# A change to a kernel

A Trainium2 kernel in Tile for eight cores. Each change is traced through the code before it is run; then its result is given, and at the end why.

## The inputs

From the reference program:

~~~python
D_MODEL = 1024
BATCH = 1
SEQ = 512
DEPTH = 1
HEAD_DIM = 64
N_MOBA_HEADS = 6
N_SB_HEADS = 6
N_MEM_HEADS = 4
MOBA_WIDTH = N_MOBA_HEADS * HEAD_DIM
SB_WIDTH = N_SB_HEADS * HEAD_DIM
MEM_WIDTH = N_MEM_HEADS * HEAD_DIM
N_MEM = 256
MOBA_BLOCK = 256
MOBA_TOPK = 3
MOBA_QCHUNK = 64
SB_QBLOCK = 128
N_BUCKETS = 32
MAX_DISTANCE = 128
N_GROUPS = 4
EXPERTS_PER_GROUP = 8
N_EXPERTS = N_GROUPS * EXPERTS_PER_GROUP
EXPERT_TOPK = 2
D_EXPERT = 512
MOE_BLOCK = 256
N_BRANCH = 3
PROJ_WIDTH = 3 * MOBA_WIDTH + 3 * SB_WIDTH + MEM_WIDTH + N_BRANCH * D_MODEL
DEEPNORM_ALPHA = (2.0 * DEPTH) ** 0.25
DEEPNORM_BETA = (8.0 * DEPTH) ** -0.25
LN_EPS = 1e-5
NEG = -1e30
kernel_name = "hybrid_moba_stickbreak_memxattn_hiermoe_deepnorm"
_drawn_inputs = setup_float32
def setup_float32(seed: int = 0) -> dict:
    key = jax.random.key(0)
    ks = jax.random.split(key, 20)
    f32 = jnp.float32
    L, D = DEPTH, D_MODEL
    def nrm(k, shape, scale):
        return jax.random.normal(k, shape, f32) * scale
    return {
        "x": nrm(ks[0], (BATCH, SEQ, D), 1.0),
        "mem": nrm(ks[1], (BATCH, N_MEM, D), 1.0),
        "w_in": nrm(ks[2], (L, D, PROJ_WIDTH), D ** -0.5),
        "w_mem_kv": nrm(ks[3], (L, D, 2 * MEM_WIDTH), D ** -0.5),
        "rel_bias": nrm(ks[4], (N_BUCKETS, N_MOBA_HEADS), 0.5),
        "w_br_moba": nrm(ks[5], (L, MOBA_WIDTH, D), MOBA_WIDTH ** -0.5),
        "w_br_sb": nrm(ks[6], (L, SB_WIDTH, D), SB_WIDTH ** -0.5),
        "w_br_mem": nrm(ks[7], (L, MEM_WIDTH, D), MEM_WIDTH ** -0.5),
        "w_out": nrm(ks[8], (L, D, D), D ** -0.5 * DEEPNORM_BETA),
        "ln1_g": 1.0 + nrm(ks[9], (L, D), 0.02),
        "ln1_b": nrm(ks[10], (L, D), 0.02),
        "w_router_group": nrm(ks[11], (L, D, N_GROUPS), D ** -0.5),
        "b_router_group": nrm(ks[12], (L, N_GROUPS), 0.01),
        "w_router_expert": nrm(ks[13], (L, D, N_EXPERTS), D ** -0.5),
        "b_router_expert": nrm(ks[14], (L, N_EXPERTS), 0.01),
        "w_gate": nrm(ks[15], (L, N_EXPERTS, D, D_EXPERT), D ** -0.5),
        "w_up": nrm(ks[16], (L, N_EXPERTS, D, D_EXPERT), D ** -0.5),
        "w_down": nrm(ks[17], (L, N_EXPERTS, D_EXPERT, D), D_EXPERT ** -0.5 * DEEPNORM_BETA),
        "ln2_g": 1.0 + nrm(ks[18], (L, D), 0.02),
        "ln2_b": nrm(ks[19], (L, D), 0.02),
    }
def setup_float32(seed=0):
    import zlib
    import numpy as np
    out = dict(_drawn_inputs(seed))
    spreads = {}
    factors = {'b_router_group': 7.592, 'b_router_expert': 7.561, 'ln2_g': 2.913, 'ln2_b': 2.842}
    for name, (base, spread) in spreads.items():
        noise = np.random.default_rng([zlib.crc32(name.encode()), seed]).standard_normal(out[name].shape)
        drawn = base * np.exp(spread * noise) if base else spread * noise
        out[name] = __import__('jax').numpy.asarray(drawn.astype(out[name].dtype))
    for name, factor in factors.items():
        out[name] = (out[name] * factor).astype(out[name].dtype)
    return out
def setup_inputs():
    return {k: jnp.asarray(v).astype(jnp.bfloat16) for k, v in setup_float32(0).items()}
~~~

## The kernel

This version passes the check below. Parts that the changes do not touch are left out, as marked.

~~~python
import math
from contextlib import ExitStack
import numpy as np
import ml_dtypes
from concourse import mybir
import concourse.bass as bass
from concourse.libnrt import PhysicalAddress, get_dma_mask_from_physical, logical_to_physical_core_id
ds = bass.ds
BF = mybir.dt.bfloat16
F32 = mybir.dt.float32
U32 = mybir.dt.uint32
ALU = mybir.AluOpType
ACT = mybir.ActivationFunctionType
AX = mybir.AxisListType
ALPHA = 2.0 ** 0.25
EPS = 1e-5
NEG = -1e30
C = 64
GROUPS = [list(range(8))]
def input_shard_spec():
    ax = ("core_a", "core_b", "hbm")
    return {
        "w_gate": (None, ax, None, None),
        "w_up": (None, ax, None, None),
        "w_down": (None, ax, None, None),
    }
def _bucket(rel):
    rel = np.maximum(rel, 0)
    relf = np.maximum(rel, 1).astype(np.float32)
    large = 16 + (np.log(relf / np.float32(16)) / np.float32(math.log(8.0)) * np.float32(16)).astype(np.int32)
    return np.where(rel < 16, rel, np.minimum(large, 31))
def _onehot():
    m = np.arange(384)
    rel = m - 127
    oh = np.zeros((33, 384))
    oh[_bucket(rel), m] = (rel >= 0).astype(np.float32)
    oh[31, :] -= 1.0
    oh[32, :] = rel < 0
    return oh.astype(ml_dtypes.bfloat16)
def kernel(tc, ins, outs):
    nc = tc.nc
    oh_d = nc.inline_tensor(_onehot(), name="const_oh")
    with tc.sbuf_pool(name="wt", bufs=1) as wp, tc.psum_pool(name="ps", bufs=7) as pp, \
# ... lines 44 to 46 left out
        sp = es.enter_context(tc.sbuf_pool(name="early", bufs=1))
        def ps(name):
            return pp.tile([128, 512], F32, name=name, tag="ps")
        def psb(name):
            return pp.tile([128, 1024], BF, name=name, tag="ps")
        def after(ins, earlier):
            tc.add_manual_dep(ins.ins, earlier.ins.name,
                              mybir.DependencyInfo(mybir.DependencyClass.NoSync, mybir.DependencyReason.DATA), reason="order")
        def table(name, earlier):
            after(nc.scalar.preload_act_table_set(name), earlier)
        pid = nc.sync.partition_id()
# ... lines 58 to 62 left out
        dum = wp.tile([128, 512], BF, name="dum")
        nc.vector.memset(dum[:], 0.0)
        wps = wpp.tile([128, 512], F32, name="wps")
        def keep_busy(n, w=512, after=None):
            for _ in range(n):
                m = tc.keep_in_program_order(nc.tensor.matmul(wps[:, 0:w], dum[:, 0:128], dum[:, 0:w], start=True, stop=True))
                if after is not None:
                    tc.add_manual_dep(m.ins, after.ins.name,
                                      mybir.DependencyInfo(mybir.DependencyClass.Sync, mybir.DependencyReason.DATA), reason="paced")
                    after = None
        keep_busy(6)
        ca = wp.tile([128, 4, 128], BF, name="ca")
        cg = wp.tile([128, 2, 128], BF, name="cg")
        nc.gpsimd.memset(cg[:, 0, :], 1.0)
        IDN, ANT, NT, NEGM = (ca[:, i, :] for i in range(4))
        ONE, NO = cg[:, 0, :], cg[:, 1, :]
        cb = wp.tile([128, 224], BF, name="cb")
        US = cb[:, 0:128]
        IOT = cb[:, 128:192]
        IO32 = cb[0:64, 128:160]
        COLG = cb[0:64, 192:224]
        selh = wp.tile([2, 128], BF, name="selh")
        SELH = selh[:]
        def select(out, src, step, base, cm, op, fill=0.0):
            nc.gpsimd.affine_select(out=out, in_=src, pattern=[[step, 128]], compare_op=op, fill=fill, base=base, channel_multiplier=cm)
# ... lines 88 to 90 left out
        x = sp.tile([128, 4, 1024], BF, name="x", tag="x")
# ... lines 92 to 94 left out
        W = sp.tile([128, 8, 3, 2, 64], BF, name="W")
        WM = sp.tile([128, 8, 4, 64], BF, name="WM")
        rb = wp.tile([33, 1], BF, name="rb")
        nc.vector.memset(rb[32:33, :], NEG)
        oh = wp.tile([33, 384], BF, name="oh")
        BAND = wp.tile([128, 240], BF, name="band")
        PAIR = wp.tile([128, 128], F32, name="pair")
        IDF = wp.tile([128, 128], F32, name="idf")
        lnr = wp.tile([2, 4, 512], BF, name="lnr")
        WRe = wp.tile([128, 2, 4, 32], BF, name="WRe")
        WRg = wp.tile([128, 2, 4, 4], BF, name="WRg")
        gb = wp.tile([128, 2, 2, 4], BF, name="gb")
        BRb = wp.tile([1, 40], BF, name="BRb")
        nc.gpsimd.memset(BRb[:], NEG)
        EPSC = wp.tile([128, 1], F32, name="epsc")[:]
# ... lines 110 to 118 left out
        def few(n):
            for _ in range(min(n, len(small))):
                o, i = small.pop(0)
                nc.sync.dma_start(out=o, in_=i)
        def head_w(t, b):
            o = b * 1152 + t * 384
            nc.sync.dma_start(out=W[:, :, t, b, :],
                              in_=win[:, ds(hab * 64 + o, 64)].rearrange("(k p) c -> p k c", p=128))
# ... lines 127 to 134 left out
        mem = sp.tile([128, 2, 1024], BF, name="mem")
# ... lines 136 to 145 left out
        WG = sp.tile([128, 8, 384], BF, name="WG")
# ... lines 147 to 149 left out
        WBR = sp.tile([128, 8, 512], BF, name="WBR")
        wchain = []
        wq = []
        def wdma(out, in_):
            wq.append((out, in_))
        def release(n, after=None):
            for _ in range(min(n, len(wq))):
# ... lines 157 to 159 left out
                if after is not None:
                    tc.add_manual_dep(d.ins, after.ins.name, dep, reason="weight stream stage")
                    after = None
                if wchain:
                    tc.add_manual_dep(d.ins, wchain[-1].ins.name,
                                      mybir.DependencyInfo(mybir.DependencyClass.NoSync, mybir.DependencyReason.DATA),
                                      reason="weight stream order")
                if len(wchain) >= 4:
                    tc.add_manual_dep(d.ins, wchain[-4].ins.name, dep, reason="weight stream depth")
# ... lines 169 to 173 left out
        WO = sp.tile([128, 4, 1024], BF, name="WO")
        for q in range(4):
            wdma(WO[:, q, :], ins["w_out"][0, ds(hp + q * 128, 128), :])
        EW = []
        def load_expert(pool, e):
            g = pool.tile([128, 8, 512], BF, name=f"wg{e}")
            u = pool.tile([128, 8, 512], BF, name=f"wu{e}")
            d = pool.tile([128, 4, 1024], BF, name=f"wd{e}")
# ... lines 182 to 212 left out
        xT = sp.tile([128, 8, 512], BF, name="xT")
# ... lines 214 to 220 left out
        xo = sp.tile([128, 8, 4, 16], BF, name="xo")
# ... lines 222 to 228 left out
        nc.gpsimd.iota(IOT, pattern=[[1, 64]], base=0, channel_multiplier=0, allow_small_or_imprecise_dtypes=True)
        nc.gpsimd.iota(COLG, pattern=[[1, 4], [0, 8]], base=0, channel_multiplier=0, allow_small_or_imprecise_dtypes=True)
# ... lines 231 to 236 left out
        brow = sp.tile([1, 384], BF, name="brow")
        nc.vector.tensor_copy(brow[:], br_ps[0:1, 0:384])
        H = sp.tile([128, 256], BF, name="H")
        bv = brow[:, 0:256]
        nc.scalar.dma_start(out=H[:], in_=bass.AP(bv.tensor, bv.offset, [list(bv.ap[0]), [1, 128], [1, 256]]))
        qT = sp.tile([128, 512], BF, name="qT")
        kTa = sp.tile([128, 512], BF, name="kTa")
        kTb = sp.tile([128, 512], BF, name="kTb")
        V = sp.tile([128, 4, 2, 64], BF, name="V")
        Vm = sp.tile([128, 2, 64], BF, name="Vm")
        qm = sp.tile([128, 512], BF, name="qm")
        km = sp.tile([128, 256], BF, name="km")
# ... lines 249 to 260 left out
        def vproj(j):
            for k in range(8):
                nc.tensor.matmul(pv[:, j * 128:(j + 1) * 128], xT[:, k, j * 128:(j + 1) * 128],
                                 W[:, k, 2].rearrange("p a c -> p (a c)"), start=(k == 0), stop=(k == 7))
        vproj(0)
        zps = {}
        SPm = sp.tile([128, 4, 512], BF, name="SPm")
        AP = sp.tile([128, 2, 4, 512], BF, name="AP", tag="x")
# ... lines 269 to 280 left out
        def gate(b):
            p = ps("g")
            for k in range(8):
                nc.tensor.matmul(p[:], WG[:, k, b * 128:(b + 1) * 128], xT[:, k, :], start=(k == 0), stop=(k == 7))
            last = nc.scalar.activation(GT[:, b, :, :].rearrange("p s (j t) -> p j s t", j=4),
                                        p[:].rearrange("p (j s t) -> p j s t", j=4, s=8), ACT.Tanh, scale=0.5)
            return last
        GT = sp.tile([128, 3, 8, 64], BF, name="GT")
        mx = sp.tile([128, 4], F32, name="mx")
        nmx = sp.tile([128, 4], F32, name="nmx")
        rs = sp.tile([128, 4], F32, name="rs")
        def moba_scores(qc):
            w = 128 * (qc + 1)
            s = ps("s")
            nc.tensor.matmul(s[:, 0:w], qT[:, qc * 128:(qc + 1) * 128], kTa[:, 0:w], start=True, stop=False)
            k0 = max(0, qc - 1)
            for kc in range(k0, qc + 1):
                nc.tensor.matmul(s[:, kc * 128:(kc + 1) * 128], H[:, (qc - kc) * 128:(qc - kc + 1) * 128], ANT,
                                 start=False, stop=(kc == qc))
            nc.vector.reduce_max(mx[:, qc:qc + 1], s[:, 0:w], axis=AX.X)
            nc.vector.tensor_scalar(nmx[:, qc:qc + 1], mx[:, qc:qc + 1], -1.0, None, op0=ALU.mult)
            nc.scalar.activation(Pa[:, qc, 0:w], s[:, 0:w], ACT.Exp, bias=nmx[:, qc:qc + 1], accum_out=rs[:, qc:qc + 1])
        def sb_sum(kc):
            w = 512 - 128 * kc
            z = zps[kc]
            for k2 in range(3, kc, -1):
                nc.tensor.matmul(z[:, (k2 - kc) * 128:w], NO, SPm[:, k2, 0:512 - 128 * k2], start=False, stop=False, skip_group_check=True)
            nc.tensor.matmul(z[:, 0:w], NT, SPm[:, kc, 0:w], start=False, stop=True, skip_group_check=True)
            nc.scalar.activation(AT[:, kc, 0:w], z[:, 0:w], ACT.Exp)
# ... lines 310 to 317 left out
        mT = sp.tile([128, 8, 256], BF, name="mT")
# ... lines 319 to 341 left out
        Yn = sp.tile([128, 4, 192], BF, name="Yn")
# ... lines 343 to 348 left out
        mm = sp.tile([128, 4], F32, name="mm")
        nmm = sp.tile([128, 4], F32, name="nmm")
        ms = sp.tile([128, 4], F32, name="ms")
        Pm = sp.tile([128, 4, 256], BF, name="Pm")
# ... lines 353 to 363 left out
        PTa = sp.tile([128, 4, 512], BF, name="PTa")
# ... lines 365 to 383 left out
        ra = sp.tile([128, 4], F32, name="ra")
# ... lines 385 to 387 left out
        PTm = sp.tile([128, 4, 2, 128], BF, name="PTm")
        t = psb("ptm")
        for qc in range(4):
            for kc in range(2):
                nc.tensor.transpose(t[:, (2 * qc + kc) * 128:(2 * qc + kc + 1) * 128], Pm[:, qc, kc * 128:(kc + 1) * 128], IDN)
        nc.vector.tensor_copy(PTm[:].rearrange("p a b c -> p (a b c)"), t[:])
        gate(1)
# ... lines 395 to 399 left out
        rm = sp.tile([128, 4], F32, name="rm")
        nc.vector.reciprocal(rm[:], ms[:])
        ymi = nc.vector.tensor_tensor(Yn[:, :, 128:192], ym[:, 0:256].rearrange("p (j c) -> p j c", j=4),
                                rm[:].unsqueeze(2).to_broadcast([128, 4, 64]), op=ALU.mult)
        release(2, ymi)
        last_tanh = gate(2)
        Gr = sp.tile([128, 3, 4, 128], BF, name="Gr")
        Yr = sp.tile([128, 3, 8, 64], BF, name="Yr")
        PMs = sp.tile([128, 2, 256], F32, name="PMs")
        PR = sp.tile([128, 2, 256], F32, name="PR")
        def cores(arm):
            base = arm.logical - arm.logical % 8
            return arm.logical % 8, [logical_to_physical_core_id(base + q, arm.node_id_4) for q in range(8)]
        def masks(phys, q):
            m = [get_dma_mask_from_physical(phys[q], d) for d in phys]
            far = min(m, key=lambda v: bin(v).count("1"))
            return [v if v == far else v & ~far or v for v in m]
        def send(cc, arm, phys, sem, pieces, whole=False):
            q = arm.logical % 8
            m = [get_dma_mask_from_physical(phys[q], d) for d in phys] if whole else masks(phys, q)
            groups = {}
            for S, a, b in pieces:
                dst = PhysicalAddress.from_phys(phys[S], node_id=arm.node_id_4)
                groups.setdefault(m[S], []).append(([a], [bass.Dst(b, rid=dst.rid, pnc=dst.pnc, write_sem=sem.sem)]))
            cc.remote_dma_fused([bass.RemoteDMATransfer(dma_engine_mask=k, pieces=v) for k, v in groups.items()])
        def lanes(phys, q, r):
            return bin(masks(phys, q)[r]).count("1")
        mixcc = es_mix.enter_context(tc.collective(replica_groups=GROUPS, shared_outs=[Gr[:], Yr[:], PR[:]], sems=5))
        for arm in tc.SwitchCoreId([mybir.EngineType.Pool], n=128):
            r, phys = cores(arm)
            def send_y(t3, sem):
                send(mixcc, arm, phys, sem, [(S, Yn[T * 16:T * 16 + 16, j, t3 * 64:t3 * 64 + 64],
                                              Yr[w * 64 + j * 16:w * 64 + j * 16 + 16, t3, r, :])
                                             for S in range(8) for w, T in ((0, S ^ 1), (1, S)) for j in range(4)])
            def send_g(b):
                g = 3 * r + b
                send(mixcc, arm, phys, mixcc.sems[2], [(S, GT[:, b, T, :], Gr[:, g // 8, g % 4, w * 64:w * 64 + 64])
                                                       for S in range(g % 8 // 4, 8, 2) for w, T in ((0, S ^ 1), (1, S))])
# ... lines 438 to 446 left out
            mixcc.wait_inc(mixcc.sems[2], sum(lanes(phys, g // 3, r) for g in range(24) if g % 8 // 4 == r % 2), acquire=[Gr[:]])
        pace = tc.keep_in_program_order(nc.tensor.matmul(wps[:], dum[:, 0:128], dum[:], start=True, stop=True))
        release(7, pace)
        table("natural_log_exp_and_others", last_tanh)
        LN = wp.tile([128, 4, 512], BF, name="LN")
        def ln_rows(i, later=None):
            p = ps("lnp")
            nc.tensor.matmul(p[:], SELH, lnr[:, i, :], start=True, stop=True)
            c = nc.scalar.copy(LN[:, i, :], p[:])
            if later is not None:
                after(c, later)
        yT = sp.tile([128, 8, 128], BF, name="yT")
        tp = [psb("ytp0"), psb("ytp1")]
        for i in range(8):
            b = i // 3
            tc.keep_in_program_order(nc.tensor.transpose(
                tp[i // 4][:, i % 4 * 128:i % 4 * 128 + 128],
                Yr[:, b, 2 * (i - 3 * b):2 * (i - 3 * b) + 2, :].rearrange("p a c -> p (a c)"), IDN))
        for i in range(2):
            nc.vector.tensor_scalar(yT[:, 4 * i:4 * i + 4], tp[i][:, 0:512].rearrange("p (i t) -> p i t", i=4), 0.5 / ALPHA, None,
                                    op0=ALU.mult)
        brp = []
        for i0, i1 in ((0, 3), (3, 6), (6, 8)):
# ... lines 470 to 476 left out
        WRb = sp.tile([128, 8, 40], BF, name="WRb")
        nc.gpsimd.memset(WRb[:], 0.0)
        nc.gpsimd.tensor_copy(WRb[:, :, 0:4], WRg[:].rearrange("p h k c -> p (h k) c"))
        nc.gpsimd.tensor_copy(WRb[:, :, 8:40], WRe[:].rearrange("p h k c -> p (h k) c"))
        WRx = wp.tile([128, 8, 40], F32, name="WRx")
        gcb = sp.tile([128, 2, 8, 64], BF, name="gcb")
        gbv = gb[:].rearrange("p i h k -> p i (h k)")
        nc.gpsimd.tensor_tensor(WRx[:], WRb[:], gbv[:, 0].unsqueeze(2).to_broadcast([128, 8, 40]), op=ALU.mult)
        for i in range(2):
            nc.gpsimd.tensor_copy(gcb[:, i], gbv[:, i].unsqueeze(2).to_broadcast([128, 8, 64]))
        p = ps("s12")
        nc.tensor.matmul(p[0:64, 40:80], ONE[0:1, 0:64], BRb[:], start=True, stop=False)
        for k in range(8):
            nc.tensor.matmul(p[0:64, 40:80], gcb[:, 1, k, :], WRb[:, k, :], start=False, stop=(k == 7))
        for k in range(8):
            nc.tensor.matmul(p[0:64, 0:40], gcb[:, 0, k, :], WRb[:, k, :], start=(k == 0), stop=(k == 7))
        S12 = wp.tile([64, 80], F32, name="S12")
        nc.scalar.copy(S12[:], p[0:64, 0:80])
        mg = sp.tile([128, 2, 4, 64], BF, name="mg")
        tb = sp.tile([128, 3, 2, 4, 64], BF, name="tb")
        Gv = Gr[:].rearrange("p b c (w t) -> p b w c t", w=2)
        def gated(b, w):
            tc.keep_in_program_order(nc.vector.scalar_tensor_tensor(
                tb[:, b, w], Gv[:, b, w], 1.0, brp[b][:, w], op0=ALU.add, op1=ALU.mult))
        def gsum(o, i0, i1):
            tc.keep_in_program_order(nc.vector.tensor_tensor(o, i0, i1, op=ALU.add))
        for w in range(2):
            gated(0, w)
# ... lines 505 to 508 left out
        def half_mix(w, mix, first):
            for c in range(4):
                for q in range(2):
                    for h in range(2):
                        o = h * 512 + q * 256
                        nc.tensor.matmul(mix[q][h * 64:(h + 1) * 64, 0:256], mg[:, w, c, :], WO[:, c, o:o + 256],
                                         start=(first and c == 0), stop=(c == 3), skip_group_check=True)
        mix = [ps("mix0"), ps("mix1")]
        for q in range(2):
            for h in range(2):
                for i in range(2):
                    nc.tensor.matmul(mix[q][h * 64:(h + 1) * 64, i * 128:i * 128 + 128],
                                     xo[:, h * 4 + q * 2 + i].rearrange("p j t -> p (j t)"), IDN, start=(i == 0), stop=False,
                                     skip_group_check=True)
        pm = [ps("pm0"), ps("pm1")]
        half_mix(0, pm, True)
        for q in range(2):
            pmi = nc.scalar.copy(PMs[:, q], pm[q][:, 0:256])
            if q == 0:
                pm0 = pmi
        ln_rows(0, pmi)
        ln_rows(1, pmi)
        half_mix(1, mix, False)
        for arm in tc.SwitchCoreId([mybir.EngineType.Pool], n=128):
            r, phys = cores(arm)
            for q in range(2):
                send(mixcc, arm, phys, mixcc.sems[3 + q], [(r ^ 1, PMs[:, q], PR[:, q])], whole=True)
            for q in range(2):
                mixcc.wait_inc(mixcc.sems[3 + q], bin(get_dma_mask_from_physical(phys[r ^ 1], phys[r])).count("1"), acquire=[PR[:, q]])
        es_mix.close()
        release(7, pm0)
        bsum = wp.tile([128, 16], F32, name="bsum")
        nc.vector.reduce_sum(bsum[:], IDF[:].rearrange("p (b c) -> p c b", b=8), axis=AX.X)
        nc.vector.tensor_copy(BAND[:, 112:128], bsum[:])
        nc.gpsimd.tensor_tensor(PAIR[:, 0:64], IDF[:, 0:64], IDF[:, 64:128], op=ALU.add)
        nc.gpsimd.tensor_scalar(PAIR[:, 64:128], PAIR[:, 0:64], 1.0 / 1024, None, op0=ALU.mult)
        nc.gpsimd.tensor_copy(PAIR[:, 0:64], PAIR[:, 64:128])
        def ln_finish(sps):
            mo = wp.tile([128, 4], F32, name="mo", bufs=2)
            nc.vector.tensor_scalar(mo[:, 2:3], sps[:, 0:1], sps[:, 0:1], sps[:, 1:2], op0=ALU.mult, op1=ALU.subtract)
            tc.keep_in_program_order(nc.scalar.activation(mo[:, 2:3], mo[:, 2:3], ACT.Ln, scale=-1.0, bias=EPSC))
            nc.scalar.activation(mo[:, 3:4], mo[:, 2:3], ACT.Exp, scale=-0.5)
            return mo, sps[:, 0:1]
        mxs = wp.tile([128, 2, 256], F32, name="mxs")
        def ln_pair(m4):
            sps = ps("sps")
            for c in range(2):
                tc.keep_in_program_order(nc.tensor.matmul(sps[:, 0:2], PAIR[:], m4[:, c, :], start=(c == 0), stop=(c == 1)))
            return sps
        m4 = wp.tile([128, 2, 2], F32, name="m4", bufs=2)
        sq = wp.tile([128, 2, 256], F32, name="sq")
        mxf = mxs[:].rearrange("p q d -> p (q d)")
        for q in range(2):
            nc.vector.tensor_tensor_reduce(mxs[:, q], mix[q][:, 0:256], PR[:, q], 1.0, 0.0, op0=ALU.add, op1=ALU.add, accum_out=m4[:, q, 0:1])
            nc.scalar.activation(sq[:, q], mxs[:, q], ACT.Square, accum_out=m4[:, q, 1:2])
        rp = [ps("rp0"), ps("rp1")]
        for k in range(4):
            tc.keep_in_program_order(nc.tensor.transpose(rp[k // 2][:, (k % 2) * 128:(k % 2 + 1) * 128], mxf[:, k:512:4], IDF[:]))
        sps = ln_pair(m4)
        es.close()
        es = ExitStack()
        sp = es.enter_context(tc.sbuf_pool(name="late", bufs=1, reuse_waits="tile"))
        load_expert(sp, 3)
        rT = sp.tile([128, 4, 128], F32, name="rT")
# ... lines 573 to 579 left out
        x1b = sp.tile([128, 512], BF, name="x1b")
        x1l = sp.tile([128, 512], BF, name="x1l")
        mo, mean = ln_finish(sps)
        xr = sp.tile([128, 512], F32, name="xr")
        x1 = sp.tile([128, 512], F32, name="x1")
        L = sp.tile([64, 40], F32, name="L")
        ed0 = sp.tile([64, 1], F32, name="nr")[:]
        g8 = sp.tile([64, 8], F32, name="g8")
        gi8 = sp.tile([64, 8], U32, name="gi8")
        inorder = tc.keep_in_program_order
        inorder(nc.vector.scalar_tensor_tensor(xr[:], mxf, mean, LN[:, 0, :], op0=ALU.subtract, op1=ALU.mult))
        inorder(nc.vector.tensor_scalar(ed0, mo[0:64, 3:4], -1.0, None, op0=ALU.mult))
        inorder(nc.vector.scalar_tensor_tensor(x1b[:], xr[:], mo[:, 3:4], LN[:, 1, :], op0=ALU.mult, op1=ALU.add))
        inorder(nc.vector.scalar_tensor_tensor(L[:], S12[:, 0:40], mean[0:64], lg[0:64, 0:40], op0=ALU.mult, op1=ALU.subtract))
        inorder(nc.vector.scalar_tensor_tensor(L[:], L[:], ed0, S12[:, 40:80], op0=ALU.mult, op1=ALU.add))
        ev = inorder(nc.vector.max(g8[:], L[:, 0:8]))
        keep_busy(3, after=ev)
        inorder(nc.vector.max_index(gi8[:], g8[:], L[:, 0:8]))
        gf = sp.tile([64, 1], F32, name="gf")
        inorder(nc.vector.tensor_copy(gf[:], gi8[:, 0:1]))
        gd = sp.tile([64, 4], F32, name="gd")
        ge = sp.tile([64, 4], F32, name="ge")
        gs = sp.tile([64, 1], F32, name="gs")
        Lm = sp.tile([64, 32], F32, name="Lm")
        inorder(nc.vector.tensor_scalar(Lm[:], COLG, gf[:], NEG, op0=ALU.not_equal, op1=ALU.mult))
        inorder(nc.vector.tensor_scalar(gd[:], L[:, 0:4], g8[:, 0:1], None, op0=ALU.subtract))
        nc.scalar.activation(ge[:], gd[:], ACT.Exp, accum_out=gs[:])
        inorder(nc.vector.tensor_tensor(Lm[:], Lm[:], L[:, 8:40], op=ALU.add))
        e8 = sp.tile([64, 8], F32, name="e8")
        ei8 = sp.tile([64, 8], U32, name="ei8")
        ev = nc.vector.max(e8[:], Lm[:])
        keep_busy(4, after=ev)
        nc.vector.max_index(ei8[:], e8[:], Lm[:])
        ef = sp.tile([64, 2], F32, name="ef")
        ed = sp.tile([64, 4], F32, name="ed")
        nc.vector.tensor_tensor(ed[:, 0:1], e8[:, 1:2], e8[:, 0:1], op=ALU.subtract)
        last_exp = nc.scalar.activation(ed[:, 1:2], ed[:, 0:1], ACT.Exp)
        H1 = sp.tile([64, 32], F32, name="H1")
        H2 = sp.tile([64, 32], F32, name="H2")
        nc.vector.tensor_copy(ef[:], ei8[:, 0:2])
        nc.vector.tensor_scalar(H1[:], IO32, ef[:, 0:1], None, op0=ALU.is_equal)
        nc.vector.tensor_scalar(H2[:], IO32, ef[:, 1:2], None, op0=ALU.is_equal)
        h2i = nc.vector.scalar_tensor_tensor(ed[:, 2:3], ed[:, 1:2], 1.0, gs[:], op0=ALU.add, op1=ALU.mult)
        nc.vector.reciprocal(ed[:, 3:4], ed[:, 2:3])
        nc.vector.scalar_tensor_tensor(H2[:], H2[:], ed[:, 1:2], H1[:], op0=ALU.mult, op1=ALU.add)
        Gd = sp.tile([64, 32], F32, name="Gd")
        gdi = nc.vector.tensor_scalar(Gd[:], H2[:], ed[:, 3:4], None, op0=ALU.mult)
        release(100, h2i)
        ln_rows(2, last_exp)
        ln_rows(3, last_exp)
        keep_busy(2, after=gdi)
        G4 = sp.tile([128, 4, 4], F32, name="G4")
        Mk = sp.tile([128, 5, 4], BF, name="Mk")
        nc.gpsimd.memset(Mk[:, 4], 0.0)
        thr = sp.tile([1, 512 // C - 1], F32, name="thr")
        for i in range(512 // C - 1):
            nc.gpsimd.memset(thr[:, i:i + 1], float(C * (i + 1)))
        X1r = sp.tile([128, 4, 2, 512], BF, name="X1r")
        with tc.collective(replica_groups=GROUPS, shared_outs=[G4[:], X1r[:]], sems=2) as cc:
            sem, sem2 = cc.sems
            for q in range(2):
                for h in range(2):
                    c = slice(q * 256, q * 256 + 256)
                    cc.remote_dma_broadcast_einops(X1r[:, :, h, c], x1b[h * 64:(h + 1) * 64, c], remote_sem=sem,
                                                   repeat="R (j p) f -> S (R p) j f", sizes={"j": 4})
# ... lines 645 to 647 left out
            cc.wait_inc(sem, 64, acquire=[X1r[:]])
        table("silu_and_others", last_exp)
        nc.vector.tensor_scalar(Mk[:, 0:4], G4[:], 0.0, None, op0=ALU.is_gt)
        ps0 = sp.tile([128, 4, 4], F32, name="ps0")
        nc.vector.tensor_scalar(ps0[:], Mk[:, 0:4], -1e6, 1e6, op0=ALU.mult, op1=ALU.add)
        pos = ps("pos")
        nc.tensor.matmul(pos[:, 0:20], US, Mk[:].rearrange("p j e -> p (j e)"), start=True, stop=False, skip_group_check=True)
        for j in range(4):
            nc.tensor.matmul(pos[:, (j + 1) * 4:20], ONE, Mk[:, j, :].unsqueeze(1).to_broadcast([128, 4 - j, 4]),
                             start=False, stop=(j == 3), skip_group_check=True)
        keep_busy(2)
        keep_busy(1, 256)
        ps4 = sp.tile([128, 4, 4], F32, name="ps4")
        nc.vector.tensor_tensor(ps4[:], ps0[:], pos[:, 0:16].rearrange("p (j e) -> p j e", j=4), op=ALU.add)
        G4b = sp.tile([128, 4, 4], BF, name="G4b")
        nc.vector.tensor_copy(G4b[:], G4[:])
        P = sp.tile([128, 4, 4, C], BF, name="P")
        for e in range(4):
            lastP = nc.vector.tensor_tensor(P[:, :, e, :], IOT.unsqueeze(1).to_broadcast([128, 4, C]),
                                    ps4[:, :, e].unsqueeze(2).to_broadcast([128, 4, C]), op=ALU.is_equal)
        x1i = nc.vector.scalar_tensor_tensor(x1[:], xr[:], mo[:, 3:4], LN[:, 1, :], op0=ALU.mult, op1=ALU.add)
        nc.gpsimd.tensor_tensor(x1l[:], x1[:], x1b[:], op=ALU.subtract)
        tc.add_manual_dep(x1i.ins, lastP.ins.name, mybir.DependencyInfo(mybir.DependencyClass.NoSync, mybir.DependencyReason.DATA),
                          reason="after dispatch")
        cm = sp.tile([1, 1], F32, name="cm")
        nc.vector.reduce_max(cm[:], pos[0:1, 16:20], axis=AX.X)
        past = sp.tile([1, 512 // C - 1], F32, name="past")
        nc.vector.tensor_scalar(past[:], thr[:], cm[:], None, op0=ALU.is_lt)
        nrf = sp.tile([1, 1], F32, name="nrf")
        nc.vector.reduce_sum(nrf[:], past[:], axis=AX.X)
        nri = sp.tile([1, 1], mybir.dt.int32, name="nri")
        nc.vector.tensor_copy(nri[:], nrf[:])
        XG = sp.tile([128, 2, 8, 128], BF, name="XG")
        PT = sp.tile([128, 3, 4, 128], BF, name="PT")
        gsl = sp.tile([128, 3], F32, name="gsl")
        Ys = sp.tile([128, 2, 1024], BF, name="Ys")
        def dispatch(P):
            for pr in range(2):
# ... lines 686 to 701 left out
                for e in range(2):
                    for i in range(2) if pr else [e]:
                        nc.vector.tensor_scalar(gsl[i * 64:i * 64 + 64, pr + e * pr:pr + e * pr + 1], gp[e * 64:e * 64 + 64, e:e + 1],
                                                1.0 / ALPHA, None, op0=ALU.mult)
                for j in range(4):
                    nc.tensor.transpose(t[:, j * 128:(j + 1) * 128], P[:, j, 2 * pr:2 * pr + 2, :].rearrange("p e c -> p (e c)"), IDN)
                nc.vector.tensor_copy(PT[:, pr], t[:, 0:512].rearrange("p (j t) -> p j t", j=4))
                if pr:
                    for i in range(2):
                        nc.gpsimd.tensor_copy(PT[64 - i * 64:128 - i * 64, 2], PT[i * 64:i * 64 + 64, 1])
        dispatch(P)
        Part = sp.tile([128, 4, 1024], BF, name="Part")
        Rr = sp.tile([128, 4, 1024], BF, name="Rr")
        def gate_up(e, extra=None, pw=None):
            pw = pw or [ps("pg"), ps("pu")]
            paced = e == 3 and extra is None
            for w in range(2):
                p = pw[w]
                for i in range(32):
                    k, f = (i // 4, i % 4) if paced else (i % 8, i // 8)
                    nc.tensor.matmul(p[:, f * 64:f * 64 + 64], EW[e][w][:, k, f * 128:(f + 1) * 128],
                                     XG[:, e // 2, k, (e % 2) * 64:(e % 2) * 64 + 64],
                                     start=(i == 0 if paced else k == 0), stop=(k == 7), skip_group_check=True)
            sg = sp.tile([128, 256], F32, name="sg", bufs=2)
            a = nc.scalar.activation(sg[:], pw[0][:, 0:256], ACT.Silu)
            hh = sp.tile([128, 4, 64], BF, name="hh" if extra is None else "hhx", bufs=4)
            nc.vector.tensor_tensor(hh[:].rearrange("p f c -> p (f c)"), sg[:], pw[1][:, 0:256], op=ALU.mult)
            return hh, a
        pinned = [False]
        def pin(f):
            return (lambda *a, **k: tc.keep_in_program_order(f(*a, **k))) if pinned[0] else f
        def down(pr, hh, py, h):
            for f in range(4):
                for i in range(2):
                    nc.tensor.matmul(py[i * 64:i * 64 + 64, :], hh[i][:, f, :], EW[2 * pr + i][2][:, f, h * 512:(h + 1) * 512],
                                     start=(f == 0), stop=(f == 3), skip_group_check=True)
        def down2(hh, py, h):
            v = EW[2][2][:, :, h * 512:(h + 1) * 512].rearrange("p f (q a c) -> p f q a c", q=2, a=2)
            for f in range(4):
                for i in range(2):
                    nc.tensor.matmul(py[i * 64:i * 64 + 64, 0:256], hh[:, f, :], v[:, f, :, 1 - i, :],
                                     start=(f == 0), stop=(f == 3), skip_group_check=True)
            o = Ys[:, 1, h * 512:(h + 1) * 512].rearrange("p (q a c) -> p q a c", q=2, a=2)
            pv = py[:, 0:256].rearrange("p (q c) -> p q c", q=2)
            nc.scalar.activation(o[0:64, :, 1, :], pv[0:64], ACT.Copy, scale=gsl[0:64, 1:2])
            nc.vector.tensor_scalar(o[64:128, :, 0, :], pv[64:128], gsl[64:128, 1:2], None, op0=ALU.mult)
        def down3(hh, pys, q):
            t = slice(q * 128, q * 128 + 128)
            for f in range(4):
                for i in range(2):
                    pin(nc.tensor.matmul)(pys[i if q == 3 else q % 2][i * 64:i * 64 + 64, t], hh[:, f, :],
                                          EW[3][2][:, f, q * 256 + i * 128:q * 256 + i * 128 + 128],
                                          start=(f == 0), stop=(f == 3), skip_group_check=True)
            o = q * 256
            for i in range(2):
                r = slice(i * 64, i * 64 + 64)
                d = Ys[r, 1, o + i * 128:o + i * 128 + 128]
                b = i if q == 3 else q % 2
                if b == 0:
                    nc.scalar.activation(d, pys[0][r, t], ACT.Copy, scale=gsl[r, 2:3])
                else:
                    nc.vector.tensor_scalar(d, pys[1][r, t], gsl[r, 2:3], None, op0=ALU.mult)
        def scale(pr, py, h):
            o = h * 512
            if pr:
                for i in range(2):
                    r = slice(i * 64, i * 64 + 64)
                    nc.scalar.activation(Ys[r, 1, o:o + 512], py[r, :], ACT.Copy, scale=gsl[r, 1 + i:2 + i])
            else:
                nc.scalar.activation(Ys[:, 0, o:o + 512], py[:], ACT.Copy, scale=gsl[:, 0:1])
        def back(pr, j, h, p):
            pin(nc.tensor.matmul)(p[:], PT[:, pr, j, :], Ys[:, pr, h * 512:(h + 1) * 512], start=(pr == 0), stop=(pr == 1),
                             skip_group_check=True)
        def overflow(nr):
            PartX = sp.tile([128, 4, 1024], BF, name="PartX")
            nc.gpsimd.memset(PartX[:], 0.0)
            psr = sp.tile([128, 4, 4], F32, name="psr")
            nc.vector.tensor_copy(psr[:], ps4[:])
            PX = sp.tile([128, 4, 4, C], BF, name="PX")
            with tc.For_i(0, nr):
                nc.vector.tensor_scalar(psr[:], psr[:], -float(C), None, op0=ALU.add)
                for e in range(4):
                    nc.vector.tensor_tensor(PX[:, :, e, :], IOT.unsqueeze(1).to_broadcast([128, 4, C]),
                                            psr[:, :, e].unsqueeze(2).to_broadcast([128, 4, C]), op=ALU.is_equal)
                dispatch(PX)
                for pr in range(2):
                    hx = [gate_up(2 * pr + i, True)[0] for i in range(2)]
                    for h in range(2):
                        py = ps("py")
                        down(pr, hx, py, h)
                        scale(pr, py, h)
                for j in range(4):
                    for h in range(2):
# ... lines 795 to 797 left out
                        o = PartX[:, j, h * 512:(h + 1) * 512]
                        nc.vector.tensor_tensor(o, a[:], o, op=ALU.add)
            return PartX
        def first(again=None):
            hh = [gate_up(e, again)[0] for e in range(3)]
            for h in range(2):
                py = ps("py")
                down(0, hh, py, h)
                scale(0, py, h)
            for h in range(2):
                down2(hh[2], ps("py"), h)
        first()
        y2 = sp.tile([128, 2, 256], BF, name="y2")
        warm = sp.tile([128, 2, 8], BF, name="warm")
        def combine(cc, PartX):
            cc.remote_dma_broadcast_einops(warm[:, 0, :], dum[:, 0:8], remote_sem=cc.sems[4], rearrange="R p S -> S p R")
            cc.wait_inc(cc.sems[4], 16, acquire=[warm[:, 0, :]])
            pys = [ps("py0"), wps]
            pw = [ps("pg"), ps("pu")]
            acc = [[ps("acc") for j in range(4)]]
            for j in range(4):
                back(0, j, 0, acc[0][j])
            X0 = sp.tile([128, 2, 512], F32, name="X0", bufs=2)
            for j in range(2):
                back(0, 2 * j + 1, 1, pys[j])
                if PartX is not None:
                    nc.vector.tensor_tensor(X0[:, j], pys[j][:], PartX[:, 2 * j + 1, 512:1024], op=ALU.add)
                elif j:
                    nc.vector.tensor_copy(X0[:, j], pys[j][:])
                else:
                    nc.scalar.copy(X0[:, j], pys[j][:])
            h3, last_silu = gate_up(3, pw=pw)
            table("natural_log_exp_and_others", last_silu)
            a1 = [ps("acc") for j in range(4)]
            acc.append([a1[1], a1[0], a1[2], a1[3]])
            pinned[0] = True
            back(0, 0, 1, acc[1][0])
            def evac(q, j):
                a = acc[q // 2][j][:, q % 2 * 256:q % 2 * 256 + 256]
                c = slice(q * 256, q * 256 + 256)
                if q >= 2 and j % 2:
                    nc.vector.tensor_tensor(Part[:, j, c], a, X0[:, j // 2, q % 2 * 256:q % 2 * 256 + 256], op=ALU.add)
                elif PartX is not None:
                    nc.vector.tensor_tensor(Part[:, j, c], a, PartX[:, j, c], op=ALU.add)
                elif q < 2 and j % 2:
                    nc.vector.tensor_copy(Part[:, j, c], a)
                else:
                    nc.scalar.copy(Part[:, j, c], a)
            esem = [cc.sems[i] for i in (0, 1, 2, 3, 10)]
            def gather(q):
                h, c = q // 2, slice(q % 2 * 256, q % 2 * 256 + 256)
                for j in range(4):
                    for i in range(2):
                        n = q % 2 * 256 + i * 128
                        pin(nc.tensor.matmul)(acc[h][j][:, n:n + 128], PT[:, 2 - i, j, :],
                                              Ys[:, 1, h * 512 + n:h * 512 + n + 128],
                                              start=(q >= 2 and j % 2 == 1), stop=True, skip_group_check=True)
                    evac(q, j)
                    if j % 2:
                        o = slice(q * 256, q * 256 + 256)
                        cc.remote_dma_broadcast_einops(Rr[:, j - 1:j + 1, o], Part[:, j - 1:j + 1, o],
                                                       remote_sem=esem[4 if q == 3 and j == 3 else q],
                                                       rearrange="R (S p) j d -> S (R p) j d")
            down3(h3, pys, 0)
            back(0, 2, 1, acc[1][2])
            down3(h3, pys, 1)
            gather(0)
            down3(h3, pys, 2)
            gather(1)
            down3(h3, pys, 3)
            gather(2)
            gather(3)
            zf = [ps("zf0"), ps("zf1")]
            for c in range(2):
                cs = slice(c * 256, c * 256 + 256)
                for i, xx in enumerate((x1b, x1l)):
                    for r in range(0, 128, 32):
                        pin(nc.tensor.matmul)(zf[c][r:r + 32, 0:256], IDN[:, r:r + 32], xx[:, cs], start=(i == 0), stop=False,
                                              skip_group_check=True, tile_position=(0, r))
            pinned[0] = False
            for q in range(4):
                o = slice(q * 256, q * 256 + 256)
                if q < 3:
                    cc.wait_inc(esem[q], 32, acquire=[Rr[:, :, o]])
                else:
                    cc.wait_inc(esem[3], 16, acquire=[Rr[:, 0:2, o]])
                    cc.wait_inc(esem[4], 16, acquire=[Rr[:, 2:4, o]])
            for h in range(2):
                for c in range(2):
                    for j in range(4):
                        o, r = 112 - j % 2 * 16, h * 64 + j // 2 * 32
                        nc.tensor.matmul(zf[c][r:r + 32, 0:256], BAND[:, o:o + 32], Rr[:, j, h * 512 + c * 256:h * 512 + c * 256 + 256],
                                         start=False, stop=(j % 2 == 1), skip_group_check=True, tile_position=(0, r))
            m4 = wp.tile([128, 2, 2], F32, name="m4", bufs=2)
            zs = sp.tile([128, 2, 256], F32, name="zs")
            nc.scalar.activation(zs[:, 0], zf[0][:, 0:256], ACT.Copy, accum_out=m4[:, 0, 0:1])
            nc.vector.tensor_scalar(zs[:, 1], zf[1][:, 0:256], 1.0, 0.0, op0=ALU.mult, op1=ALU.add, accum_out=m4[:, 1, 0:1])
            nc.scalar.activation(sq[:, 0], zf[0][:, 0:256], ACT.Square, accum_out=m4[:, 0, 1:2])
            nc.vector.tensor_tensor_reduce(sq[:, 1], zs[:, 1], zs[:, 1], 1.0, 0.0, op0=ALU.mult, op1=ALU.add, accum_out=m4[:, 1, 1:2])
            sps = ln_pair(m4)
            mo2, mean2 = ln_finish(sps)
            xr2 = sp.tile([128, 2, 256], F32, name="xr2")
            for c in range(2):
                tc.keep_in_program_order(nc.vector.scalar_tensor_tensor(
                    xr2[:, c], zf[c][:, 0:256], mean2, LN[:, 2, c * 256:c * 256 + 256], op0=ALU.subtract, op1=ALU.mult))
                tc.keep_in_program_order(nc.vector.scalar_tensor_tensor(
                    y2[:, c], xr2[:, c], mo2[:, 3:4], LN[:, 3, c * 256:c * 256 + 256], op0=ALU.mult, op1=ALU.add))
        nr = nc.values_load(nri[0:1, 0:1], engines=mybir.ALL_ENGINES, min_val=0, max_val=512 // C - 1)
        Ft = sp.tile([128, 2, 2, 4, 256], BF, name="F")
        nc.gpsimd.memset(Ft[:], 0.0)
        F = Ft[:]
        with tc.collective(replica_groups=GROUPS, shared_outs=[Rr[:], warm[:], F], sems=11) as cc:
            with tc.If(nr > 0, preferred_fallthrough_block=False) as cmp:
                PartX = overflow(nr)
                dispatch(P)
                first(True)
                combine(cc, PartX)
            with cmp.Else():
                combine(cc, None)
            fsem = [cc.sems[i] for i in (5, 6, 8, 9)]
            cc.remote_dma_broadcast_einops(warm[:, 1, :], dum[:, 0:8], remote_sem=cc.sems[7], rearrange="R p S -> S p R")
            cc.wait_inc(cc.sems[7], 16, acquire=[warm[:, 1, :]])
            for arm in tc.SwitchCoreId([mybir.EngineType.Pool], n=128):
                r = arm.logical % 8
                base = arm.logical - r
                dst = PhysicalAddress.from_phys(logical_to_physical_core_id(base, arm.node_id_4), node_id=arm.node_id_4)
                mask = get_dma_mask_from_physical(arm.pa.phys, dst.phys)
                for c in range(2):
                    for h in range(2):
                        cc.remote_dma_fused([bass.RemoteDMATransfer(
                            dma_engine_mask=mask,
                            pieces=[([y2[h * 64 + j * 16:h * 64 + j * 16 + 16, c, :]],
                                     [bass.Dst(F[r * 16:r * 16 + 16, c, h, j, :], rid=dst.rid, pnc=dst.pnc,
                                               write_sem=fsem[c * 2 + h].sem)])
                                    for j in range(4)])])
                if r == 0:
                    total = 0
                    for q in range(8):
                        src = logical_to_physical_core_id(base + q, arm.node_id_4)
                        total += bin(get_dma_mask_from_physical(src, dst.phys)).count("1")
                    for c in range(2):
                        for h in range(2):
                            cc.wait_inc(fsem[c * 2 + h], total, acquire=[F[:, c, h]])
        ov = outs[0][0].rearrange("(j p) (h c d) -> p c j h d", p=128, h=2, c=2)
        for c in range(2):
            for h in range(2):
                eng = nc.sync if h == 0 else nc.scalar
                eng.dma_start(out=ov[:, c, :, h], in_=F[:, c, h])
        es.close()
~~~

## The check

Each version is built for the chip and then run in the instruction-level simulator with its race detector on. The run must end, and the outputs must be finite and agree with the reference within bounds. A version can fail by a data race, a semaphore race, a deadlock, NaN or inf, wrong values, a read of memory that it has not written, or a refusal by the build. The simulator fills memory that was never written with NaN and refuses most reads of bytes that still belong to an earlier tile. Tile gives a tile its slot at its first write; tiles of one tag take their slots in the order in which the code first writes them, while other ready work may be reordered; a deadlock over slots is found when the kernel is built. The race detector takes semaphore waits and drains, with what follows from them, as order. Queue order serves between TensorE's matmuls and transposes, except in the row-tile case below; on another engine it does not order a compute instruction's write after an earlier compute instruction's read, whatever the distance. It also counts as data races, when nothing orders them, two engines on one PSUM bank and 32-partition quadrant, reads included; two matmuls from different row tiles of one tiling mode into one bank and quadrant; and two Pool instructions in which different Q7 cores both read or both write the same 16 partitions, the cores being counted from each operand's start partition. A wait on an engine's compute instruction covers its earlier compute instructions. Most reads of SBUF or PSUM bytes last written under another tensor's name are refused, padding included.

## Change 1, to the kernel above

~~~diff
--- before.py
+++ after.py
@@ -543,6 +543,10 @@
         nc.gpsimd.tensor_tensor(PAIR[:, 0:64], IDF[:, 0:64], IDF[:, 64:128], op=ALU.add)
         nc.gpsimd.tensor_scalar(PAIR[:, 64:128], PAIR[:, 0:64], 1.0 / 1024, None, op0=ALU.mult)
         nc.gpsimd.tensor_copy(PAIR[:, 0:64], PAIR[:, 64:128])
+        SC = wp.tile([128, 3, 128], F32, name="pairs")
+        for i, f in enumerate((-1.0, 128.0, -128.0)):
+            nc.gpsimd.tensor_scalar(SC[:, i], PAIR[:], f, None, op0=ALU.mult)
+        NPAIR, P128, N128 = SC[:, 0], SC[:, 1], SC[:, 2]
         def ln_finish(sps):
             mo = wp.tile([128, 4], F32, name="mo", bufs=2)
             nc.vector.tensor_scalar(mo[:, 2:3], sps[:, 0:1], sps[:, 0:1], sps[:, 1:2], op0=ALU.mult, op1=ALU.subtract)
@@ -827,7 +831,6 @@
                 else:
                     nc.scalar.copy(X0[:, j], pys[j][:])
             h3, last_silu = gate_up(3, pw=pw)
-            table("natural_log_exp_and_others", last_silu)
             a1 = [ps("acc") for j in range(4)]
             acc.append([a1[1], a1[0], a1[2], a1[3]])
             pinned[0] = True
@@ -872,7 +875,8 @@
                 cs = slice(c * 256, c * 256 + 256)
                 for i, xx in enumerate((x1b, x1l)):
                     for r in range(0, 128, 32):
-                        pin(nc.tensor.matmul)(zf[c][r:r + 32, 0:256], IDN[:, r:r + 32], xx[:, cs], start=(i == 0), stop=False,
+                        own4 = IDN.rearrange("p (h b a t) -> p h a b t", h=2, b=2, a=2)[:, r // 64, r // 32 % 2]
+                        pin(nc.tensor.matmul)(zf[c][r:r + 32, 0:256], own4, xx[:, cs], start=(i == 0), stop=False,
                                               skip_group_check=True, tile_position=(0, r))
             pinned[0] = False
             for q in range(4):
@@ -885,17 +889,28 @@
             for h in range(2):
                 for c in range(2):
                     for j in range(4):
-                        o, r = 112 - j % 2 * 16, h * 64 + j // 2 * 32
+                        o, r = 112 - j // 2 * 16, h * 64 + j % 2 * 32
                         nc.tensor.matmul(zf[c][r:r + 32, 0:256], BAND[:, o:o + 32], Rr[:, j, h * 512 + c * 256:h * 512 + c * 256 + 256],
-                                         start=False, stop=(j % 2 == 1), skip_group_check=True, tile_position=(0, r))
+                                         start=False, stop=(j >= 2), skip_group_check=True, tile_position=(0, r))
             m4 = wp.tile([128, 2, 2], F32, name="m4", bufs=2)
-            zs = sp.tile([128, 2, 256], F32, name="zs")
-            nc.scalar.activation(zs[:, 0], zf[0][:, 0:256], ACT.Copy, accum_out=m4[:, 0, 0:1])
-            nc.vector.tensor_scalar(zs[:, 1], zf[1][:, 0:256], 1.0, 0.0, op0=ALU.mult, op1=ALU.add, accum_out=m4[:, 1, 0:1])
+            zs = sp.tile([128, 256], F32, name="zs")
+            nc.scalar.activation(zs[:], zf[0][:, 0:256], ACT.Copy, accum_out=m4[:, 0, 0:1])
             nc.scalar.activation(sq[:, 0], zf[0][:, 0:256], ACT.Square, accum_out=m4[:, 0, 1:2])
-            nc.vector.tensor_tensor_reduce(sq[:, 1], zs[:, 1], zs[:, 1], 1.0, 0.0, op0=ALU.mult, op1=ALU.add, accum_out=m4[:, 1, 1:2])
-            sps = ln_pair(m4)
-            mo2, mean2 = ln_finish(sps)
+            bn = sp.tile([128, 2, 3], F32, name="bn")
+            msq = sp.tile([128, 2], F32, name="msq")
+            nc.vector.bn_stats(bn[:].rearrange("p a b -> p (a b)"), zf[1][:, 0:256])
+            nc.vector.tensor_tensor(msq[:], bn[:, :, 1], bn[:, :, 1], op=ALU.mult)
+            sps = ps("sps")
+            terms = [(0, PAIR[:], m4[:, 0, 0:1]), (1, PAIR[:], m4[:, 0, 1:2]), (2, NPAIR, m4[:, 0, 0:1])]
+            terms += [(o, m, bn[:, i, 1:2]) for i in range(2) for o, m in ((0, P128), (2, N128))]
+            terms += [(1, PAIR[:], bn[:, i, 2:3]) for i in range(2)]
+            terms += [(1, P128, msq[:, i:i + 1]) for i in range(2)]
+            for i, (o, m, v) in enumerate(terms):
+                inorder(nc.tensor.matmul(sps[:, o:o + 1], m, v, start=(i == 0), stop=(i == len(terms) - 1), skip_group_check=True))
+            mo2 = wp.tile([128, 4], F32, name="mo", bufs=2)
+            mean2 = sps[:, 0:1]
+            inorder(nc.vector.tensor_scalar(mo2[:, 2:3], sps[:, 0:1], sps[:, 2:3], sps[:, 1:2], op0=ALU.mult, op1=ALU.add))
+            nc.gpsimd.tensor_scalar(mo2[:, 3:4], mo2[:, 2:3], EPS / ALPHA ** 2, -0.5, op0=ALU.add, op1=ALU.pow)
             xr2 = sp.tile([128, 2, 256], F32, name="xr2")
             for c in range(2):
                 tc.keep_in_program_order(nc.vector.scalar_tensor_tensor(
@@ -926,7 +941,7 @@
                     for h in range(2):
                         cc.remote_dma_fused([bass.RemoteDMATransfer(
                             dma_engine_mask=mask,
-                            pieces=[([y2[h * 64 + j * 16:h * 64 + j * 16 + 16, c, :]],
+                            pieces=[([y2[h * 64 + j % 2 * 32 + j // 2 * 16:h * 64 + j % 2 * 32 + j // 2 * 16 + 16, c, :]],
                                      [bass.Dst(F[r * 16:r * 16 + 16, c, h, j, :], rid=dst.rid, pnc=dst.pnc,
                                                write_sem=fsem[c * 2 + h].sem)])
                                     for j in range(4)])])
~~~

### Trace

1. Hunks in order.
 - New `SC` in `wp` ([128,3,128] F32, tag "pairs"): three Pool multiples of `PAIR`.
 - The natural-log table preload after `gate_up(3)` is removed.
 - The identity matmuls into `zf` take the permuted stationary `own4`.
 - The `BAND` matmuls swap the roles of j%2 and j//2.
 - Statistics: `zs` shrinks, `bn` and `msq` appear, 13 single-column matmuls fill `sps` columns 0 to 2, and `mo2` comes from DVE and then Pool with `pow`.
 - The source rows of the `y2` send are permuted.

2. `SC`. `PAIR[:, 0:64]` gets `IDF` halves added, `PAIR[:, 64:128]` gets that times 1/1024, and the copy brings it back to 0:64. Then f=-1 gives -1/1024 entries, f=128 gives 1/8, f=-128 gives -1/8. Could these read `PAIR` before the copy lands? They are traced after it on overlapping bytes, and Tile derives the dependency. Every operand starts at partition 0, so Q7 core k handles the same 16 partitions throughout. All operands are SBUF, legal for Pool.

3. Space. `SC` adds 1536 bytes. In the late pool `zs` falls from 2048 to 1024, while `bn` and `msq` take 32 each after padding. The net is +576 there, but +1536 beside the early pool. The visible early tiles come to about 102 KB. Three experts take 24,576 each, and `wp` holds about 21 KB. Together this is near 197,000 of about 212,800 (the Trainium skill gives about 208 KiB usable). Left-out lines stop the total from being formed exactly, and no overrun is shown.

4. Table removal. Does any later ACT instruction need Ln or Exp? After `gate_up(3)` come `scalar.copy`, `ACT.Copy` with scale or accumulator, and `ACT.Square`. The former `ln_finish(sps)` in `combine` held the only later Ln and Exp, and it is gone. The first `ln_finish` runs before the silu table. Copy is filler in every set according to the Trainium skill, and Square was already used under another set. The removed call produced no data and its only edge was its own ordering.

5. `own4`. The column of `IDN` is h*64 + b*32 + a*16 + t. After `"p h a b t"`, indexing `[r // 64, r // 32 % 2]` fixes h and a, leaving [128,2,16] with steps 32 and 1.
 - r=0: columns 0..15 and 32..47, so rows 0..15 receive x1 j=0 and rows 16..31 receive j=2.
 - r=32: columns 16..31 and 48..63, which are j=1 and j=3.
 - r=96: 80..95 and 112..127, which are h=1, j=1 and j=3.

 Row = h*64 + j%2*32 + j//2*16. Is the 3-D stationary legal? Its 32 elements match 32 output partitions, partitions come only from dim 0, and the later steps stay inside the row. This is a new form for the stationary side in the printed code; nothing shown rules it out.

6. `BAND`. `bsum` lies at 112:128, so a window starting at o places it at offset 112-o.
 - j=0: o=112, r=h*64, rows 0..15 of the strip.
 - j=1: o=112, r=h*64+32.
 - j=2: o=96, r=h*64, rows 16..31.
 - j=3: o=96, r=h*64+32.

 These equal step 5's rows. Each strip gets j and j+2; `stop=(j >= 2)` marks the second. Each identity `start` clears bank × its quadrant, and the four strips are different quadrants. Every tile keeps row position 0, so no two row tiles meet. `BAND` columns outside 112:128 are filled on left-out lines; window 96:128 was used before, so its extent is unchanged.

7. Sending `y2`. The piece for j starts at h*64 + j%2*32 + j//2*16: j=0→0, 1→32, 2→16, 3→48, and h=1 adds 64. Destination `F[..., j, :]` is unchanged, as are byte and semaphore counts. `LN[:, 2]` and `LN[:, 3]` come through `SELH`, one row of `lnr` per h block as the two-row operand suggests, so permutation inside a block does not disturb them. `PAIR` joins p and p+64, also permuted alike.

8. Statistics. Does the formula agree? c=0 gives sum and square sum from ACT. c=1: `bn_stats` over 256 elements gives even and odd groups of 128, each with count, mean and count times variance.
 - Column 0: (S0 + 128·me + 128·mo)/1024 = mean.
 - Column 2 is its negative.
 - Column 1: (Q0 + Me + Mo + 128·me² + 128·mo²)/1024 = E[z²].

 `msq` supplies the squares. This rests on the third field being count times variance; the Trainium skill does not say. The use of P128 on the square and plain `PAIR` on the field is consistent with that.

9. Bits in `sps`. Term 0 starts on column 0 and clears the bank in all quadrants. Terms 1 and 2 meet clear bits in columns 1 and 2, so they overwrite. Term 3 adds to column 0, term 4 to column 2, and term 12 adds to column 1. The Trainium skill's PSUM page gives exactly this per-column rule, and all terms are held in program order. No later `start` resets a partial sum. `m4[:, 1]` is now unwritten, and no term reads it. `sq[:, 1]` likewise has no reader here.

10. PSUM contention. ACT reads `zf[0]`, DVE reads `zf[1]`, and later DVE reads both. Tile serialises the same-bank pairs of two engines. `sps` is first written after `zf`, as before, so the seven-slot order py0, pg, pu, 4 acc, 4 acc, 2 zf, sps is unchanged.

11. `mo2`. DVE computes mean·(-mean)+E[z²], a positive variance, with one PSUM tensor input and two fp32 pointer scalars. Pool then reads `mo2[:, 2:3]` from SBUF, adds EPS/ALPHA² and raises to -0.5. Is the epsilon consistent? `gsl` carries 1/ALPHA with x1 unscaled, so z is divided by ALPHA and its variance by ALPHA². `pow` on Pool is a new operation; no page forbids it. The tag "mo" with bufs=2 has the same three users: the first LN, If and Else. The first's last reader `x1i` comes earlier. Pool waits on `esem` precede this data and depend on nothing it produces, so no cycle forms.

12. Names: `inorder`, `PAIR`, `NPAIR`, `P128` and `N128` are bound in the enclosing function before `combine` is called. `bn` and `msq` are written before their matmul reads. The ACT-written `zs` has no reader.

13. No fault was found. The riskiest new access is the permuted `own4` strip added to the `BAND` sum, closed by `o, r = 112 - j // 2 * 16, h * 64 + j % 2 * 32` and the matching send rows. Residual risk lies in builder acceptance of `pow` on Pool or the 3-D stationary, and in the third `bn_stats` field. The forecast is a pass.

Verdict before the run: it passes the check (chance of passing: 80 in 100).

### Result

The version was refused by the build.

~~~text
AssertionError: matmul: the stationary operand (lhsT) lowers to [[512, 128], [32, 2], [1, 16]], which must be a [K, M] pattern with exactly one free dimension (got 3 dims including the partition dim); slice or rearrange lhsT so its free dims merge (the compiler back end: "RHS AP can only have one free dimension")
~~~

## Trying a fix

The message rejects the stationary operand of a matmul. Its row step of 512 is that of `ca`, 4 × 128 elements, so the operand is `own4`, cut from `IDN`. After h and a are fixed, `"p h a b t"` leaves b with step 32 and count 2, and t with step 1 and count 16. A run of 16 cannot merge with a step of 32, so two free dimensions remain, where exactly one is allowed. The added `own4` line and its use in the matmul set this off. A repair that keeps the row order can supply the same 32 columns with one free step. Two matmuls of 16 columns would start outputs inside a 32-row strip. A permuted identity, copied once beside `SC` and sliced by `r`, keeps the row order. No other added stationary has this form.

~~~diff
--- before.py
+++ after.py
@@ -548,4 +548,8 @@
             nc.gpsimd.tensor_scalar(SC[:, i], PAIR[:], f, None, op0=ALU.mult)
         NPAIR, P128, N128 = SC[:, 0], SC[:, 1], SC[:, 2]
+        OWN = wp.tile([128, 128], BF, name="own")
+        for r in range(0, 128, 32):
+            nc.gpsimd.tensor_copy(OWN[:, r:r + 32].rearrange("p (b t) -> p b t", b=2),
+                                  IDN.rearrange("p (h b a t) -> p h a b t", h=2, b=2, a=2)[:, r // 64, r // 32 % 2])
         def ln_finish(sps):
             mo = wp.tile([128, 4], F32, name="mo", bufs=2)
@@ -876,6 +880,5 @@
                 for i, xx in enumerate((x1b, x1l)):
                     for r in range(0, 128, 32):
-                        own4 = IDN.rearrange("p (h b a t) -> p h a b t", h=2, b=2, a=2)[:, r // 64, r // 32 % 2]
-                        pin(nc.tensor.matmul)(zf[c][r:r + 32, 0:256], own4, xx[:, cs], start=(i == 0), stop=False,
+                        pin(nc.tensor.matmul)(zf[c][r:r + 32, 0:256], OWN[:, r:r + 32], xx[:, cs], start=(i == 0), stop=False,
                                               skip_group_check=True, tile_position=(0, r))
             pinned[0] = False
~~~

`OWN[:, r:r + 32]` has one free step of 1 and the column order that `own4` named, so the strips still match the `BAND` sums and the send rows. The four Pool copies start at partition 0 and write disjoint columns. The tile adds 256 bytes to `wp` beside the 1536 of `SC`; left-out lines make the total uncertain. The refusal came before `bn_stats` and `pow` on Pool were built, so a fault there may have been hidden. Chance of passing: 77 in 100.

The patched version was refused by the build.

~~~text
AssertionError: tensor_scalar on nc.gpsimd: op0=add and op1=pow must each be one of bypass, add, subtract, mult, max, min, is_equal, is_gt, is_ge, is_le, is_lt, the Pool engine's TENSOR_SCALAR op set (neuron-cc: NCC_IXCG966 "Instruction engine check failed (Pool)"; a bit-vector op pair is a Vector-engine-only form there, NCC_IBIR766). not_equal and the bit-vector ops run on nc.vector.tensor_scalar; divide, pow, mod and abs_max on neither engine's tensor_scalar
~~~

### A second try, on top of the first

The run shows that the first try's cause was right: the stationary refusal is gone, and a second fault that it hid now shows. The message names `op0=add` and `op1=pow` on Pool's `tensor_scalar`. That is the added line that writes `mo2[:, 3:4]`, the only printed `pow`. Neither Pool nor the Vector engine accepts `pow` there, so moving the line would not help. A repair must raise variance plus epsilon to -0.5 by another path. The kernel already has one in `ln_finish`: `Ln` with bias `EPSC`, then `Exp` with scale -0.5. Here `mo2[:, 2:3]` is mean·(-mean) + E[z²], already positive, so `Ln` needs no scale of -1. One natural-log table serves both functions after `Silu`, so the removed preload returns. The new statistics and row order stay.

~~~diff
--- before.py
+++ after.py
@@ -836,4 +836,5 @@
                     nc.scalar.copy(X0[:, j], pys[j][:])
             h3, last_silu = gate_up(3, pw=pw)
+            table("natural_log_exp_and_others", last_silu)
             a1 = [ps("acc") for j in range(4)]
             acc.append([a1[1], a1[0], a1[2], a1[3]])
@@ -914,5 +915,6 @@
             mean2 = sps[:, 0:1]
             inorder(nc.vector.tensor_scalar(mo2[:, 2:3], sps[:, 0:1], sps[:, 2:3], sps[:, 1:2], op0=ALU.mult, op1=ALU.add))
-            nc.gpsimd.tensor_scalar(mo2[:, 3:4], mo2[:, 2:3], EPS / ALPHA ** 2, -0.5, op0=ALU.add, op1=ALU.pow)
+            inorder(nc.scalar.activation(mo2[:, 2:3], mo2[:, 2:3], ACT.Ln, bias=EPSC))
+            nc.scalar.activation(mo2[:, 3:4], mo2[:, 2:3], ACT.Exp, scale=-0.5)
             xr2 = sp.tile([128, 2, 256], F32, name="xr2")
             for c in range(2):
~~~

Both activations are forms that `ln_finish` already uses on a tile of the same tag, and `EPSC` served this second normalisation before the change. No new tile or semaphore appears. The build reached the `pow` line, so `OWN`, `bn_stats` and the 13 matmuls were accepted when traced. What remains open is the space that `SC` and `OWN` take in `wp`, and whether the third `bn_stats` field is count times variance. Chance of passing: 83 in 100.

The patched version passed the check.

The run confirms both repairs within the check's bounds, and its values agree with reading the third `bn_stats` field as count times variance, though the patched version was not run on a chip. The build also accepted the space, which the left-out lines had kept open. The patch cures both refusals. It gives up the removal of the table switch and the Pool step. No run tested the restored preload alone. The last forecast's "the 13 matmuls" is false: `terms` holds 3 + 4 + 2 + 2 = 11.

## Why change 1 failed

Two build rules, both stated by the messages, decide the case. Outside the DoubleRow perf modes, which this kernel does not use, a stationary operand must reduce to one free dimension; two dimensions, each of count above 1, merge only if the outer step equals the inner step times the inner count. Before the change, `IDN[:, r:r + 32]` met this with one contiguous run. For the second, `pow` is in the `tensor_scalar` op set of neither Pool nor the Vector engine; before the change `ln_finish` formed the same power with `ACT.Ln` and `ACT.Exp`.

On a chip. The build refuses this version, so no program exists and nothing reaches a chip.

The trace in hindsight. Step 5 went wrong. It derived the failing pattern exactly, "leaving [128,2,16] with steps 32 and 1", and asked whether it was legal. It then accepted it because "Its 32 elements match 32 output partitions" and "nothing shown rules it out". It took the rule that partitions come from dim 0, which permits later dimensions in general, as sufficient for the stationary operand.

The printed code offered a warning, though no proof: the earlier `lhsT` operands reduce to one free dimension, as the slice `IDN[:, r:r + 32]` does, while multi-dimensional views appear on the moving side, as in `v[:, f, :, 1 - i, :]`. Step 13 did name the 3-D stationary as a residual risk.

Step 11 also let `pow` on Pool through because "no page forbids it". The second run refused it. No other printed line uses that operation, and step 13 again named it only as a risk. Step 4's finding that no later instruction needs Ln or Exp rested on it; the patched version needs both again.

Steps 1 and 9 miscount the matmuls into `sps`: of the 11 entries in `terms` the last is term 10, so there is no term 12. Step 10 lists the slots in the order of the `ps` calls; by first writes the first four `acc` tiles come before `py0`, `pg` and `pu`, though the change leaves that order as it was. Step 11 speaks of Pool waits on `esem`, but `cc.wait_inc` as called here only declares the count, and the later reads of `Rr` wait for it. None of these slips bears on either refusal.

To carry over. When a change feeds a rearranged view to a matmul as `lhsT`, write out its [step, count] list and check that the free dimensions merge into one (dimensions of count 1 aside, outer step equal to inner step times inner count). A correct element count does not settle it. Treat an operation that no passing line uses on that engine as unproven.
